# A change to a kernel

A Trainium2 kernel in raw Bass for eight cores. Each change is traced through the code before it is run; then its result is given, and at the end why.

## The inputs

From the reference program:

~~~python
D_MODEL = 1024
BATCH = 32
SEQ = 2048
DEPTH = 2
N_MIXERS = 2
N_MEM = 256
HG_HEADS = 8
HG_DK = D_MODEL // HG_HEADS
HG_DV = D_MODEL // HG_HEADS
D_MIX = HG_HEADS * HG_DV
HG_CHUNK = 16
CONV_WIDTH = 3
XA_HEADS = 4
XA_DH = 128
D_XA = XA_HEADS * XA_DH
D_IN = 4 * D_MIX + D_XA
D_CAT = D_MIX + D_XA
N_HGRN = (DEPTH + 1) // 2
N_CONV = DEPTH // 2
DN_ALPHA = (2 * DEPTH) ** 0.25
DN_BETA = (8 * DEPTH) ** -0.25
LN_EPS = 1e-5
RMS_EPS = 1e-5
kernel_name = "hgrn2_shortconv_memxattn_deepnorm_hybrid"
def setup_inputs(seed: int = 0) -> dict:
    key = jax.random.key(seed)
    ks = jax.random.split(key, 14)
    f32 = jnp.float32
    x = jax.random.normal(ks[0], (BATCH, SEQ, D_MODEL), f32)
    mem = jax.random.normal(ks[1], (BATCH, N_MEM, D_MODEL), f32)
    w_in = jax.random.normal(ks[2], (DEPTH, D_MODEL, D_IN), f32) * D_MODEL ** -0.5
    w_out = jax.random.normal(ks[3], (DEPTH, D_CAT, D_MODEL), f32) * (D_CAT ** -0.5 * DN_BETA)
    ln_g = 1.0 + 0.02 * jax.random.normal(ks[4], (DEPTH, D_MODEL), f32)
    ln_b = 0.02 * jax.random.normal(ks[5], (DEPTH, D_MODEL), f32)
    hgrn_lb_logits = 0.1 * jax.random.normal(ks[6], (N_HGRN + 1, D_MIX), f32)
    hgrn_norm_w = 1.0 + 0.02 * jax.random.normal(ks[7], (N_HGRN, HG_DV), f32)
    conv_w = jax.random.normal(ks[8], (N_CONV, CONV_WIDTH, D_MIX), f32) * CONV_WIDTH ** -0.5
    mem_ln_g = 1.0 + 0.02 * jax.random.normal(ks[9], (D_MODEL,), f32)
    mem_ln_b = 0.02 * jax.random.normal(ks[10], (D_MODEL,), f32)
    w_mem_kv = jax.random.normal(ks[11], (D_MODEL, 2 * D_XA), f32) * D_MODEL ** -0.5
    return {"x": x, "mem": mem, "w_in": w_in, "w_out": w_out, "ln_g": ln_g, "ln_b": ln_b,
            "hgrn_lb_logits": hgrn_lb_logits, "hgrn_norm_w": hgrn_norm_w, "conv_w": conv_w,
            "mem_ln_g": mem_ln_g, "mem_ln_b": mem_ln_b, "w_mem_kv": w_mem_kv}
~~~

## The kernel

This version passes the check below. Parts that the changes do not touch are left out, as marked.

~~~python
import numpy as np
from contextlib import ExitStack
import concourse.bass as bass
import concourse.mybir as mybir
from concourse.bass_utils import run_bass_kernel_spmd
F32 = mybir.dt.float32
BF16 = mybir.dt.bfloat16
AF = mybir.ActivationFunctionType
ALU = mybir.AluOpType
D = 1024
DIN = 4608
NMEM = 256
ST = 512
ALPHA = 4.0 ** 0.25
LN_EPS = 1e-5
RMS_EPS = 1e-5
XA_SCALE = 128.0 ** -0.5
NCORES = 8
RING = "ABCD"
BANKS = RING + "EFGH"
NPARTS = 9
NRES = 3
KEYS_BY_DMA = 24
PROBS_BY_DMA = 24
ROWS_BY_DMA = 2
CASTING = 24
CAT_SLOTS = {"h": 12, "x0": 5, "c": 11, "x1": 5}
class Queue:
    def __init__(self, eng):
        self.eng = eng
        self.met = {}
    def wait_ge(self, sem, value):
        if value > self.met.get(sem.name, 0):
            self.eng.wait_ge(sem, value)
            self.met[sem.name] = value
class Fills:
    def __init__(self):
        self.count = {b: 0 for b in BANKS}
        self.number = {}
        self.bank = {}
        self.turn = 0
    def next(self, bank, name):
        if bank is None:
            bank = RING[self.turn % len(RING)]
            self.turn += 1
        self.bank[name] = bank
        self.number[name] = self.count[bank]
        self.count[bank] += 1
        return bank, self.number[name]
SEMS = (
    ["full_" + b for b in BANKS] + ["drained_" + b for b in BANKS]
    + ["consts", "eps", "mhalf", "ident", "fresh", "zero", "params", "affine", "lng0", "lng1", "lbl", "lbp", "convw", "normw", "lbsig"]
    + ["mem_in0", "mem_in1", "mstat", "mvar", "mlog", "mrstd", "mneg", "mnorm", "mscale", "mtb", "ktok", "xtb0", "xtb1"]
    + [f"stage{i}" for i in range(9)] + ["recast", "bounce0", "bounce1", "wo_back0", "wo_back1"] + [f"x_raw{c}" for c in range(8)] + ["x_first0", "x_first1"]
    + [f"{n}{i}" for n in ("part", "back") for i in range(NPARTS)] + [f"wo_load{i}" for i in range(4)]
    + [f"{n}{i}" for n in ("x_res", "stored") for i in range(NRES)] + ["x_in0", "x_in1"]
    + ["lf", "en", "ed", "dgx", "rs", "rsg", "sq", "scan", "rho", "dsub", "carry", "dgd", "rho0", "ktb", "qtb", "ub", "state",
       "halo_in", "halo_out", "cv0", "cv1", "cv2", "mgate", "conv",
       "xmax", "xrec", "xp", "xpt", "lnst", "lnag", "lneps", "lnlog", "lnrstd", "lnc", "lnout", "xbb"]
)
class Kernel:
    def __init__(self, nc, es, nseq, slen):
        self.nc, self.nseq, self.slen = nc, nseq, slen
        self.nsub = slen // ST
        self.nsb = nseq * self.nsub
        self.nunits = 8 * self.nsb
        self.nsteps = self.nunits + 18
        self.sem = {n: es.enter_context(nc.semaphore(n)) for n in SEMS}
        self.fills = Fills()
        self.part_no = {}
        self.read_no = {}
        self.tile_no = {}
        self.tile_of_step = {}
        self.mtiles = 2 * nseq
        self.groups = [(0, 1)] + [(a, min(a + 2, nseq)) for a in range(1, nseq, 2)]
        for s in range(self.nsteps):
            for part in self.parts(s):
                self.part_no[part] = len(self.part_no)
            if s == PROBS_BY_DMA:
                self.by_pe_count = len(self.read_no)
            if self.memory_read(s):
                self.read_no[self.memory_read(s)] = len(self.read_no)
            if self.out_tile(s):
                self.tile_of_step[s] = len(self.tile_no)
                self.tile_no[self.out_tile(s)] = len(self.tile_no)
        self.tiles = list(self.tile_no)
        self.heads_list = list(self.read_no)
        self.part_list = list(self.part_no)
        self.cast_list = []
        begins = {}
        for s in range(self.nsteps):
            begins[s] = len(self.cast_list)
            self.cast_list += self.unit_casts(s) + self.other_casts(s)
        self.cast_no = {part: f for f, part in enumerate(self.cast_list)}
        self.stage_of, self.stage_turn, self.stage_before = [], [], []
        last, turns = {}, {}
        for f in range(len(self.cast_list)):
            if f < begins[8]:
                t = (0, 1, 5, 6, 7, 2, 3, 4)[f % 8]
            elif f < begins[15]:
                t = (0, 5, 6, 7)[f % 4]
            elif f < begins[18]:
                t = (0, 5, 6, 7, 8)[f % 5]
            else:
                t = (0, 1, 7, 8)[f % 4]
            self.stage_of.append(t)
            self.stage_before.append(last.get(t))
            turns[t] = turns.get(t, 0) + 1
            self.stage_turn.append(turns[t])
            last[t] = f
        self.stage_last = last
        self.bounce_after = max(f for f in range(begins[8]) if self.stage_of[f] == 1) + 1
        self.loads_of, self.backs_of = {}, {}
        loads, backs = [0] * NPARTS, [0] * NPARTS
        for part, n in self.part_no.items():
            r = n % NPARTS
            if part not in self.cast_no:
                loads[r] += 1
                self.loads_of[part] = loads[r]
            elif self.goes_back(part):
                backs[r] += 1
                self.backs_of[part] = backs[r]
        self.wo_loads, self.wo_fresh = {}, {}
        loads, layer = 0, 0
        for l, sb, tt in self.tiles:
            if tt == 0:
                self.wo_fresh[l, sb] = l != layer
                loads, layer = loads + (l != layer), l
                self.wo_loads[l, sb] = loads
    def has_unit(self, u):
        return 0 <= u < self.nunits
    def memory_read(self, s):
        it, j = divmod(s, 8)
        l, sb, h = (1, it - 2, j) if j < 4 else (0, it, j - 4)
        return (l, sb, h) if 0 <= sb < self.nsb else None
    def out_tile(self, s):
        it, j = divmod(s, 8)
        l, sb, tt = (1, it - 3, j + 2) if j < 2 else (0, it - 1, j - 2) if j < 6 else (1, it - 2, j - 6)
        return (l, sb, tt) if 0 <= sb < self.nsb else None
    def is_short(self, s):
        return self.has_unit(s) and not self.out_tile(s)
    def memory_parts(self, s):
        if 2 <= s <= 5:
            return [("k", 0, s - 2), ("w", 0, s - 2)]
        if 11 <= s <= 14 and self.nseq > 1:
            return [("k", 1, s - 11), ("w", 1, s - 11)]
        return []
    def part_groups(self, part):
        return range(1, len(self.groups)) if part[1] else (0,)
    def rows_by_pe(self, s):
        tile = self.out_tile(s - 1)
        return tile[1:] if tile and tile[0] == 0 and tile[1] < ROWS_BY_DMA else None
    def group_of(self, sq):
        return (sq + 1) // 2
    def memory_rows(self, s, after=0):
        s -= after
        if s == 0:
            return 1
        if 3 <= s and s - 1 < self.mtiles:
            return s - 1
        return None
    def memory_columns(self, n):
        return self.memT[0][:, :, n * 128:(n + 1) * 128] if n < 2 else self.memT[1][:, :, (n - 2) * 128:(n - 1) * 128]
    def group_columns(self, g):
        a, b = self.groups[g]
        return self.memT[0] if g == 0 else self.memT[1][:, :, (a - 1) * 256:(b - 1) * 256]
    def out_pieces(self, s):
        if 1 <= s < 5:
            return [("o", 0, s - 1)]
        if 5 <= s < 9:
            return [("o", 0, 2 * s - 6), ("o", 0, 2 * s - 5)]
        if 10 <= s < 18:
            n = s - 10
            return [("o", 1, i) for i in range((3 * n + 1) // 2, (3 * n + 4) // 2)]
        return []
    def unit_parts(self, s):
        return [(0, s, a) for a in (1, 0, 3, 2)] if self.has_unit(s) else []
    def other_parts(self, s):
        out = []
        if self.memory_read(s):
            l, sb, h = self.memory_read(s)
            out += [(l, 8 * sb + h, 4)]
        out += self.memory_parts(s)
        if self.has_unit(s - 14):
            out += [(1, s - 14, a) for a in (0, 1, 2, 3)]
        return out
    def parts(self, s):
        return self.unit_parts(s) + self.other_parts(s)
    def is_cast(self, part):
        if part[0] in ("k", "w"):
            return part[1] == 0
        return part[1] < (8 if part[0] else 16)
    def goes_back(self, part):
        return self.is_cast(part) and (part[0] != 0 or part[1] >= 8)
    def home(self, part):
        if part[0] in ("k", "w"):
            return (part[0], 0, part[2])
        return part[0], part[1] % 8 + (0 if part[0] else 8), part[2]
    def unit_casts(self, s):
        return [part for part in self.unit_parts(s) if self.is_cast(part)]
    def other_casts(self, s):
        return self.out_pieces(s) + [part for part in self.other_parts(s) if self.is_cast(part)]
    def ready(self, part):
        if part in self.cast_no:
            return self.sem["recast"], self.cast_no[part] + 1
        return self.sem[f"part{self.part_no[part] % NPARTS}"], 16 * self.loads_of[part]
    def written_back(self, part):
        return self.sem[f"back{self.part_no[part] % NPARTS}"], 16 * self.backs_of[part]
    def full(self, *name):
        f = self.fills
        return self.sem["full_" + f.bank[name]], f.number[name] + 1
    def drained(self, *name):
        f = self.fills
        return self.sem["drained_" + f.bank[name]], f.number[name] + 1
    def drain(self, *name):
        return self.sem["drained_" + self.fills.bank[name]]
    def psum(self, *name):
        return self.bank[self.fills.bank[name]]
    def cat(self, kind, n):
        return self.cats[kind][:, n % CAT_SLOTS[kind], :]
    def sb(self, es, name, shape, dt):
        return es.enter_context(self.nc.sbuf_tensor(name, list(shape), dt))
    def ps(self, es, name, shape, dt):
        return es.enter_context(self.nc.psum_tensor(name, list(shape), dt))
def io_tensors(k):
    nc, nt = k.nc, k.nseq * k.slen
    k.x_d = nc.dram_tensor("x", [nt, D], F32, kind="ExternalInput").ap()
    k.xt_d = nc.dram_tensor("xt", [8, 128, nt], F32, kind="ExternalInput").ap()
    k.mem_d = nc.dram_tensor("mem", [k.nseq * NMEM, D], F32, kind="ExternalInput").ap()
    k.win_d = nc.dram_tensor("w_in", [2, 36, 128, D], F32, kind="ExternalInput").ap()
    k.wout_d = nc.dram_tensor("w_out", [2, 12, 128, D], F32, kind="ExternalInput").ap()
    k.lng_d = nc.dram_tensor("ln_g", [2, D], F32, kind="ExternalInput").ap()
    k.lnb_d = nc.dram_tensor("ln_b", [2, D], F32, kind="ExternalInput").ap()
    k.lbl_d = nc.dram_tensor("hgrn_lb_logits", [128, 2, 8], F32, kind="ExternalInput").ap()
    k.nw_d = nc.dram_tensor("hgrn_norm_w", [128, 1], F32, kind="ExternalInput").ap()
    k.cw_d = nc.dram_tensor("conv_w", [128, 3, 8], F32, kind="ExternalInput").ap()
    k.mg_d = nc.dram_tensor("mem_ln_g", [1, D], F32, kind="ExternalInput").ap()
    k.mb_d = nc.dram_tensor("mem_ln_b", [1, D], F32, kind="ExternalInput").ap()
    k.wkv_d = nc.dram_tensor("w_mem_kv", [8, 128, D], F32, kind="ExternalInput").ap()
    k.y_d = nc.dram_tensor("y", [nt, D], F32, kind="ExternalOutput").ap()
    k.winB = nc.dram_tensor("winB", [2, 36, 128, D], BF16, kind="Internal").ap()
    k.woutB = nc.dram_tensor("woutB", [2, 12, 128, D], BF16, kind="Internal").ap()
    k.wkvB = nc.dram_tensor("wkvB", [8, 128, D], BF16, kind="Internal").ap()
    k.x1_d = nc.dram_tensor("x1", [nt, D], F32, kind="Internal").ap()
def weight_rows(part):
    if part[0] == "o":
        return part
    if part[0] in ("k", "w"):
        return "kv", 0, part[2] + (4 if part[0] == "w" else 0)
    l, u, a = part
    return "in", l, 32 + u % 8 if a == 4 else 4 * (u % 8) + a
def weights_f32(k, part):
    kind, l, row = weight_rows(part)
    return k.wout_d[l, row, :, :] if kind == "o" else k.wkv_d[row, :, :] if kind == "kv" else k.win_d[l, row, :, :]
def weights_bf16(k, part):
    kind, l, row = weight_rows(part)
    return k.woutB[l, row, :, :] if kind == "o" else k.wkvB[row, :, :] if kind == "kv" else k.winB[l, row, :, :]
def tiles(k, es):
    k.ident = k.sb(es, "ident", [128, 128], BF16)
    k.ones = k.sb(es, "ones", [128, 128], BF16)
    k.cmask = k.sb(es, "cmask", [128, 128], F32)
    k.lng = [k.sb(es, f"lng{l}", [128, D], F32) for l in range(2)]
    k.lnb = [k.sb(es, f"lnb{l}", [128, D], F32) for l in range(2)]
    k.KT = k.sb(es, "KT", [128, 4, k.nseq * 256], BF16)
    k.VV = k.sb(es, "VV", [128, 2 * k.nseq, 512], BF16)
    k.lbl = k.sb(es, "lbl", [128, 2, 8], F32)
    k.lbp = k.sb(es, "lbp", [128, 3, 8], F32)
    k.convw = k.sb(es, "convw", [128, 3, 8], F32)
    k.normw = k.sb(es, "normw", [128, 1], F32)
    k.mhalf = k.sb(es, "mhalf", [128, 1], F32)
    k.lneps = k.sb(es, "lneps", [128, 1], F32)
    k.rmseps = k.sb(es, "rmseps", [128, 1], F32)
    k.mstat = k.sb(es, "mstat", [128, 2, 6], F32)
    k.mmv = k.sb(es, "mmv", [128, 4], F32)
    k.wp = [k.sb(es, f"wp{i}", [128, 8, 128], BF16) for i in range(NPARTS)]
    k.xTa = [k.sb(es, f"xTa{i}", [128, 8, ST], BF16) for i in range(2)]
    k.W = [k.sb(es, f"W{h}", [128, 128], F32) for h in range(8)]
    k.bcar = k.sb(es, "bcar", [128, 8], F32)
    k.rho = k.sb(es, "rho", [128, 8, 5], F32)
    k.dg = [k.sb(es, f"dg{i}", [128, 8], F32) for i in range(2)]
    k.halo = k.sb(es, "halo", [128, 8, 2], F32)
    k.lnst = [k.sb(es, f"lnst{i}", [128, 2, 6], F32) for i in range(2)]
    k.lnmv = [k.sb(es, f"lnmv{i}", [128, 6], F32) for i in range(2)]
    k.wo = k.sb(es, "wo", [128, 2, 12, ST], BF16)
    k.xTb = [k.sb(es, f"xTb{i}", [128, 8, ST], BF16) for i in range(2)]
    k.xbb = [k.sb(es, f"xbb{i}", [128, D], BF16) for i in range(2)]
    k.xres = [k.sb(es, f"xres{i}", [128, D], F32) for i in range(NRES)]
    k.cats = {n: k.sb(es, "cat_" + n, [128, CAT_SLOTS[n], ST], BF16) for n in ("h", "x0")}
    late = k.sb(es, "cat_late", [128, CAT_SLOTS["c"] + CAT_SLOTS["x1"], ST], BF16)
    k.cats["c"], k.cats["x1"] = late[:, 0:CAT_SLOTS["c"], :], late[:, CAT_SLOTS["c"]:, :]
    k.stg = k.sb(es, "stg", [128, D], F32)
    k.bounce = [k.lnb[1][:, i * 512:(i + 1) * 512].bitcast(BF16) for i in range(2)]
    k.stage = [k.lng[1][:], k.lnb[1][:]] + [t[:] for t in k.xres]
    k.stage += [k.xTb[1][:, 4 * i:4 * i + 4, :].rearrange("p a f -> p (a f)").bitcast(F32) for i in range(2)] + [k.stg[:]]
    k.stage += [late[:, 7:11, :].rearrange("p a f -> p (a f)").bitcast(F32)]
    k.thf = k.sb(es, "thf", [128, ST], F32)
    k.qf = k.sb(es, "qf", [128, ST], F32)
    k.lf = k.sb(es, "lf", [128, ST], F32)
    k.Dt = k.sb(es, "Dt", [128, ST], F32)
    k.En = k.sb(es, "En", [128, ST], F32)
    k.rs = k.En
    k.gf = [k.sb(es, f"gf{i}", [128, ST], F32) for i in range(2)]
    k.vb = [k.sb(es, f"vb{i}", [128, ST], BF16) for i in range(2)]
    k.qtb = [k.sb(es, f"qtb{i}", [128, ST], BF16) for i in range(2)]
    k.ktb = k.sb(es, "ktb", [128, ST], BF16)
    k.ktok = k.sb(es, "ktok", [128, ST], BF16)
    k.Ab = k.sb(es, "Ab", [128, ST], BF16)
    k.Ub = k.sb(es, "Ub", [128, ST], BF16)
    k.sqb = k.sb(es, "sqb", [128, ST], BF16)
    k.zab = k.sb(es, "zab", [128, 2 * ST], F32)
    k.zaf, k.bcp = k.zab[:, 0:ST], k.zab[:, ST:2 * ST]
    k.ub = k.sb(es, "ub", [128, ST + 2], F32)
    k.sgcv = k.sb(es, "sgcv", [128, 2 * ST], F32)
    k.sg, k.cv = k.sgcv[:, 0:ST], k.sgcv[:, ST:2 * ST]
    k.mlg, k.mlb = k.zab[:, :], k.sgcv[:, :]
    k.mtb = k.ub[:, 0:ST].bitcast(BF16)
    k.memT = [k.xTb[0][:, 0:4, :].rearrange("p a f -> p (a f)").rearrange("p (k f) -> p k f", k=8),
              late[:, 0:12, :].rearrange("p a f -> p (a f)").rearrange("p (k f) -> p k f", k=8)]
    k.mt = [late[:, 12:16, :].rearrange("p a f -> p (a f)").bitcast(F32), k.xTb[0][:, 4:8, :].rearrange("p a f -> p (a f)").bitcast(F32)]
    k.qx = k.sb(es, "qx", [128, ST], BF16)
    k.nmx = k.sb(es, "nmx", [128, 4], F32)
    k.den = k.sb(es, "den", [128, 4], F32)
    k.rden = k.sb(es, "rden", [128, 4], F32)
    k.E = k.sb(es, "E", [128, 4, 256], F32)
    k.P = k.sb(es, "P", [128, 4, 256], BF16)
    k.PT = k.sb(es, "PT", [128, 4, 2, 128], BF16)
    k.xraw = [t[:] for t in (k.thf, k.qf, k.lf, k.Dt, k.En, k.gf[0], k.gf[1])] + [k.E[:, 2:4, :].rearrange("p a m -> p (a m)")]
    k.bank = {b: k.ps(es, "pb" + b, [128, ST], F32) for b in BANKS}
def projection(k, part):
    if part[0] in ("k", "w"):
        return part[0] * 2, part[1] * (k.nseq // 2), part[2]
    l, u, a = part
    if a == 4:
        return ("xq", l, u // 8, u % 8)
    return (("zq", "zf", "v", "zg"), ("za", "zb", "zc", "zs"))[l][a], u
def tensor_program(k, pe):
    T, S, F = k.nc.tensor, k.sem, k.fills
    def open_bank(b, *name):
        b, n = F.next(b, name)
        pe.wait_ge(S["drained_" + b], n)
        return k.bank[b], S["full_" + b]
    def weights(part):
        pe.wait_ge(*k.ready(part))
        return k.wp[k.part_no[part] % NPARTS]
    def project(part, xT):
        p, full = open_bank(None, *projection(k, part))
        wp = weights(part)
        for kc in range(8):
            if part == (0, 0, 1):
                pe.wait_ge(S[f"x_first{kc % 2}"], kc // 2 + 1)
            mm = T.matmul(p[:], lhsT=wp[:, kc, :], rhs=xT[:, kc, :], start=(kc == 0), stop=(kc == 7))
        mm.then_inc(full, 1)
    def project_rows(part, xT):
        p, full = open_bank(None, *projection(k, part))
        wp = weights(part)
        for c in range(4):
            cs = slice(c * 128, (c + 1) * 128)
            for kc in range(8):
                mm = T.matmul(p[:, cs], lhsT=xT[:, kc, cs], rhs=wp[:, kc, :], start=(kc == 0), stop=(kc == 7))
        mm.then_inc(full, 1)
    def memory_transposes(n):
        p, full = open_bank("E", "mt", n)
        pe.wait_ge(S["ident"], 1)
        pe.wait_ge(S["mtb"], n + 1)
        pb = p[:].bitcast(BF16).rearrange("p (k t) -> p k t", k=8)
        for kc in range(8):
            mm = T.transpose(out=pb[:, kc, :], in_=k.mtb[:, kc * 128:(kc + 1) * 128], identity=k.ident[:])
        mm.then_inc(full, 1)
    def memory_keys(part):
        wp = weights(part)
        for g in k.part_groups(part):
            cols = k.group_columns(g)
            n = cols.shape[2]
            p, full = open_bank(None, "kk", g, part[2])
            pe.wait_ge(*k.drained("mt", 2 * k.groups[g][1] - 1))
            for kc in range(8):
                mm = T.matmul(p[:, 0:n], lhsT=wp[:, kc, :], rhs=cols[:, kc, :], start=(kc == 0), stop=(kc == 7))
            mm.then_inc(full, 1)
    def memory_values(part):
        wp = weights(part)
        for g in k.part_groups(part):
            cols = k.group_columns(g)
            p, full = open_bank(None, "ww", g, part[2])
            pe.wait_ge(*k.drained("mt", 2 * k.groups[g][1] - 1))
            for mc in range(cols.shape[2] // 128):
                cs = slice(mc * 128, (mc + 1) * 128)
                for kc in range(8):
                    mm = T.matmul(p[:, cs], lhsT=cols[:, kc, cs], rhs=wp[:, kc, :], start=(kc == 0), stop=(kc == 7))
            mm.then_inc(full, 1)
    def unit_scores(u):
        pe.wait_ge(S["ktb"], u + 1)
        if u < KEYS_BY_DMA:
            p, full = open_bank("E", "kt", u)
            pb = p[:].bitcast(BF16)
            for c in range(4):
                cs = slice(c * 128, (c + 1) * 128)
                mm = T.transpose(out=pb[:, cs], in_=k.ktb[:, cs], identity=k.ident[:])
            mm.then_inc(full, 1)
# ... lines 399 to 404 left out
    def unit_state(u):
        p, full = open_bank("G", "ds", u)
        if u < KEYS_BY_DMA:
            pe.wait_ge(*k.drained("kt", u))
        else:
            pe.wait_ge(S["ktok"], 16 * (u - KEYS_BY_DMA + 1))
        pe.wait_ge(*k.drained("v", u))
        for c in range(4):
            cs = slice(c * 128, (c + 1) * 128)
            mm = T.matmul(p[:, cs], lhsT=k.ktok[:, cs], rhs=k.vb[u % 2][:, cs], start=True, stop=True)
        mm.then_inc(full, 1)
    def unit_out(u):
        p, full = open_bank("H", "o", u)
        pe.wait_ge(*k.drained("sc", u))
        pe.wait_ge(S["ub"], 4 * u + 4)
        for c in range(4):
            cs = slice(c * 128, (c + 1) * 128)
            T.matmul(p[:, cs], lhsT=k.vb[u % 2][:, cs], rhs=k.Ab[:, cs], start=True, stop=False)
            mm = T.matmul(p[:, cs], lhsT=k.Ub[:, cs], rhs=k.qtb[u % 2][:, cs], start=False, stop=True)
        mm.then_inc(full, 1)
    def unit_square_sums(u):
        pe.wait_ge(S["zero"], 1)
        p, full = open_bank("G", "ss", u)
        pe.wait_ge(S["sq"], u + 1)
        T.matmul(p[:], lhsT=k.ones[:], rhs=k.sqb[:], start=True, stop=True).then_inc(full, 1)
    def read_scores(l, sb, h):
        pe.wait_ge(*k.drained("xq", l, sb, h))
        sq = sb // k.nsub
        pe.wait_ge(*k.drained("kk", k.group_of(sq), h))
        for half, b in enumerate("FG"):
            p, full = open_bank(b, "xs", l, sb, h, half)
            for i in range(2):
                tt = 2 * half + i
                mm = T.matmul(p[:, i * 256:(i + 1) * 256], lhsT=k.qx[:, tt * 128:(tt + 1) * 128], rhs=k.KT[:, h, sq * 256:(sq + 1) * 256], start=True, stop=True)
            mm.then_inc(full, 1)
    def read_transposes(l, sb, h):
        p, full = open_bank("E", "pt", l, sb, h)
        pe.wait_ge(S["xp"], k.read_no[l, sb, h] + 1)
        pb = p[:].bitcast(BF16).rearrange("p (b t) -> p b t", b=8)
        for b in range(8):
            mm = T.transpose(out=pb[:, b, :], in_=k.P[:, b // 2, b % 2 * 128:(b % 2 + 1) * 128], identity=k.ident[:])
        mm.then_inc(full, 1)
    def read_values(l, sb, h):
        n = k.read_no[l, sb, h]
        sq = sb // k.nsub
        p, full = open_bank("E", "xv", l, sb, h)
        pe.wait_ge(*k.drained("ww", k.group_of(sq), h))
        if n < k.by_pe_count:
            pe.wait_ge(*k.drained("pt", l, sb, h))
        else:
            pe.wait_ge(S["xpt"], 16 * (n - k.by_pe_count + 1))
        for mc in range(2):
            mm = T.matmul(p[:].rearrange("p (a t) -> p a t", a=4), lhsT=k.VV[:, 2 * sq + mc, h * 128:(h + 1) * 128], rhs=k.PT[:, :, mc, :], start=(mc == 0), stop=(mc == 1))
        mm.then_inc(full, 1)
# ... lines 459 to 471 left out
    def transposes(sb, tt):
        p, full = open_bank("E", "yt", sb, tt)
        pe.wait_ge(S["xbb"], 4 * sb + tt + 1)
        pb = p[:].bitcast(BF16).rearrange("p (k t) -> p k t", k=8)
        for kc in range(8):
            mm = T.transpose(out=pb[:, kc, :], in_=k.xbb[tt % 2][:, kc * 128:(kc + 1) * 128], identity=k.ident[:])
        mm.then_inc(full, 1)
    def conv_part(v, a):
        if v % 8 == 0 and a == 0:
            if v // 8 < ROWS_BY_DMA:
                pe.wait_ge(*k.drained("yt", v // 8, 3))
            else:
                for i in range(2):
                    pe.wait_ge(S[f"xtb{i}"], 16 * 2 * (v // 8 + 1 - ROWS_BY_DMA))
        project((1, v, a), k.xTb[v // 8 % 2])
    def memory_projections(s):
        for part in k.memory_parts(s):
            if part[0] == "k":
                memory_keys(part)
            else:
                memory_values(part)
# ... lines 493 to 550 left out
def scalar_program(k, act):
    A, S = k.nc.scalar, k.sem
# ... lines 553 to 557 left out
    def memory_rstd(n):
        act.wait_ge(S["eps"], 1)
        act.wait_ge(S["mvar"], n + 1)
        A.activation(out=k.mmv[:, 1:2], in_=k.mmv[:, 1:2], func=AF.Ln, bias=k.lneps[:, 0:1]).then_inc(S["mlog"], 1)
        act.wait_ge(S["mlog"], n + 1)
        A.activation(out=k.mmv[:, 2:3], in_=k.mmv[:, 1:2], func=AF.Exp, scale=-0.5).then_inc(S["mrstd"], 1)
    def row_rstd(l, sb, tt):
        n = k.tile_no[l, sb, tt]
        mv = k.lnmv[n % 2]
        act.wait_ge(S["lneps"], n + 1)
        A.activation(out=mv[:, 2:3], in_=mv[:, 1:2], func=AF.Ln).then_inc(S["lnlog"], 1)
        act.wait_ge(S["lnlog"], n + 1)
        A.activation(out=mv[:, 2:3], in_=mv[:, 2:3], func=AF.Exp, scale=-0.5).then_inc(S["lnrstd"], 1)
    def memory_norm(n):
        act.wait_ge(S["mneg"], n + 1)
        A.activation(out=k.mt[n % 2], in_=k.mt[n % 2], func=AF.Identity, scale=k.mmv[:, 2:3], bias=k.mmv[:, 3:4]).then_inc(S["mnorm"], 1)
    def memory_columns(n):
        act.wait_ge(*k.full("mt", n))
        pb = k.psum("mt", n)[:].bitcast(BF16).rearrange("p (k t) -> p k t", k=8)
        A.copy(out=k.memory_columns(n), in_=pb).then_inc(k.drain("mt", n), 1)
    def memory_keys(g, h):
        a, b = k.groups[g]
        act.wait_ge(*k.full("kk", g, h))
        A.copy(out=k.KT[:, h, 256 * a:256 * b], in_=k.psum("kk", g, h)[:, 0:256 * (b - a)]).then_inc(k.drain("kk", g, h), 1)
    def memory_values(g, h):
        a, b = k.groups[g]
        act.wait_ge(*k.full("ww", g, h))
        A.copy(out=k.VV[:, 2 * a:2 * b, h * 128:(h + 1) * 128], in_=k.psum("ww", g, h)[:, 0:256 * (b - a)].rearrange("p (m f) -> p m f", f=128)).then_inc(k.drain("ww", g, h), 1)
    def unit_forget(u):
        act.wait_ge(S["ktb"], u)
        act.wait_ge(*k.full("zf", u))
        A.activation(out=k.thf[:], in_=k.psum("zf", u)[:], func=AF.Tanh, scale=0.5).then_inc(k.drain("zf", u), 1)
    def unit_query(u):
        act.wait_ge(S["qtb"], u)
        act.wait_ge(*k.full("zq", u))
        A.activation(out=k.qf[:], in_=k.psum("zq", u)[:], func=AF.Silu).then_inc(k.drain("zq", u), 1)
    def unit_gate(u):
        if u >= 2:
            act.wait_ge(*k.drained("o", u - 2))
        act.wait_ge(*k.full("zg", u))
        A.activation(out=k.gf[u % 2][:], in_=k.psum("zg", u)[:], func=AF.Silu).then_inc(k.drain("zg", u), 1)
    def unit_log(u):
        h = u % 8
        act.wait_ge(S["lbp"], 3)
        act.wait_ge(S["carry"], u)
        act.wait_ge(*k.drained("zf", u))
        A.activation(out=k.lf[:], in_=k.thf[:], func=AF.Ln, scale=k.lbp[:, 0, h:h + 1], bias=k.lbp[:, 1, h:h + 1]).then_inc(S["lf"], 1)
    def unit_value(u):
        if u >= 2:
            act.wait_ge(*k.full("o", u - 2))
        act.wait_ge(*k.full("v", u))
        A.copy(out=k.vb[u % 2][:], in_=k.psum("v", u)[:]).then_inc(k.drain("v", u), 1)
    def unit_decay(u):
        dg = k.dg[u % 2]
        act.wait_ge(S["ktb"], u)
        if u >= 2:
            act.wait_ge(*k.drained("o", u - 2))
        act.wait_ge(S["dsub"], u + 1)
        A.activation(out=k.En[:], in_=k.Dt[:], func=AF.Exp, scale=-1.0).then_inc(S["en"], 1)
        act.wait_ge(S["en"], u + 1)
        A.activation(out=k.Dt[:], in_=k.Dt[:], func=AF.Exp).then_inc(S["ed"], 1)
        act.wait_ge(S["dgd"], u + 1)
        A.activation(out=dg[:, 4:8], in_=dg[:, 0:4], func=AF.Exp).then_inc(S["dgx"], 1)
    def unit_squares(u):
        if u >= 1:
            act.wait_ge(*k.full("ss", u - 1))
        act.wait_ge(*k.full("o", u))
        A.activation(out=k.sqb[:], in_=k.psum("o", u)[:], func=AF.Square).then_inc(S["sq"], 1)
    def unit_rms(u):
        if u >= 1:
            act.wait_ge(*k.drained("o", u - 1))
        act.wait_ge(*k.full("ss", u))
        act.wait_ge(S["zero"], 1)
        act.wait_ge(S["ktb"], min(u + 2, k.nunits))
        A.activation(out=k.rs[:], in_=k.psum("ss", u)[:], func=AF.Ln, scale=1.0 / 128.0, bias=k.rmseps[:, 0:1]).then_inc(k.drain("ss", u), 1)
        act.wait_ge(*k.drained("ss", u))
        A.activation(out=k.rs[:], in_=k.rs[:], func=AF.Exp, scale=-0.5).then_inc(S["rs"], 1)
    def read_query(l, sb, h):
        n = k.read_no[l, sb, h]
        if n >= 1:
            act.wait_ge(*k.full("xs", *k.heads_list[n - 1], 1))
        act.wait_ge(*k.full("xq", l, sb, h))
        A.activation(out=k.qx[:], in_=k.psum("xq", l, sb, h)[:], func=AF.Copy, scale=XA_SCALE).then_inc(k.drain("xq", l, sb, h), 1)
    def read_exp(l, sb, h):
        n = k.read_no[l, sb, h]
        act.wait_ge(S["xmax"], 2 * n + 2)
        act.wait_ge(S["xrec"], n)
        act.wait_ge(S["xp"], n)
        act.wait_ge(S["ident"], 1)
        for tt in range(4):
            name = ("xs", l, sb, h, tt // 2)
            op = A.activation(out=k.E[:, tt, :], in_=k.psum(*name)[:, tt % 2 * 256:(tt % 2 + 1) * 256], func=AF.Exp, bias=k.nmx[:, tt:tt + 1], accum_out=k.den[:, tt:tt + 1])
            if tt % 2:
                op.then_inc(k.drain(*name), 1)
    def read_probs(l, sb, h):
        n = k.read_no[l, sb, h]
        if n > k.by_pe_count:
            act.wait_ge(S["xpt"], 16 * (n - k.by_pe_count))
        elif n >= 1:
            act.wait_ge(*k.full("pt", *k.heads_list[n - 1]))
        act.wait_ge(S["xrec"], n + 1)
        for tt in range(4):
            op = A.activation(out=k.P[:, tt, :], in_=k.E[:, tt, :], func=AF.Copy, scale=k.rden[:, tt:tt + 1])
        op.then_inc(S["xp"], 1)
    def read_out(l, sb, h):
        kind, n = ("x0", "x1")[l], 4 * sb + h
        old = n - CAT_SLOTS[kind]
        if old >= 0:
            act.wait_ge(*k.full("y", l, old // 4, 3, 1))
        elif l == 1:
            act.wait_ge(*k.full("ww", len(k.groups) - 1, 3))
        act.wait_ge(*k.full("xv", l, sb, h))
        A.copy(out=k.cat(kind, n), in_=k.psum("xv", l, sb, h)[:]).then_inc(k.drain("xv", l, sb, h), 1)
    def row_cast(l, sb, tt):
        old = 4 * sb + tt - 2
        if old >= 4 * ROWS_BY_DMA:
            act.wait_ge(S[f"xtb{tt % 2}"], 16 * ((old - 4 * ROWS_BY_DMA) // 2 + 1))
        elif old >= 0:
            act.wait_ge(*k.full("yt", old // 4, old % 4))
        n = k.tile_no[l, sb, tt]
        act.wait_ge(S["lnout"], n + 1)
        A.copy(out=k.xbb[tt % 2][:], in_=k.xres[n % NRES][:]).then_inc(S["xbb"], 1)
    def conv_a(v):
        act.wait_ge(S["mtb"], k.mtiles)
        act.wait_ge(S["mgate"], v)
        act.wait_ge(*k.full("za", v))
        A.copy(out=k.zaf[:], in_=k.psum("za", v)[:]).then_inc(k.drain("za", v), 1)
    def conv_b(v):
        if v >= 1:
            act.wait_ge(*k.drained("zc", v - 1))
        act.wait_ge(*k.full("zb", v))
        A.copy(out=k.bcp[:], in_=k.psum("zb", v)[:]).then_inc(k.drain("zb", v), 1)
    def conv_gate(v):
        act.wait_ge(S["conv"], v)
        act.wait_ge(*k.full("zs", v))
        A.activation(out=k.sg[:], in_=k.psum("zs", v)[:], func=AF.Silu).then_inc(k.drain("zs", v), 1)
    def conv_tap2(v):
        c = v % 8
        act.wait_ge(S["convw"], 16)
        act.wait_ge(S["conv"], v)
        act.wait_ge(*k.drained("zc", v))
        A.activation(out=k.cv[:], in_=k.ub[:, 2:ST + 2], func=AF.Copy, scale=k.convw[:, 2, c:c + 1]).then_inc(S["cv0"], 1)
# ... lines 700 to 728 left out
        for part in k.memory_parts(s):
# ... lines 730 to 752 left out
def vector_program(k, dve):
    V, S = k.nc.vector, k.sem
# ... lines 755 to 760 left out
    def memory_stats(n):
        dve.wait_ge(S[f"mem_in{n % 2}"], 16 * (n // 2 + 1))
        dve.wait_ge(S["mnorm"], n)
        for hf in range(2):
            V.bn_stats(out=k.mstat[:, hf, :], in_=k.mt[n % 2][:, hf * 512:(hf + 1) * 512]).then_inc(S["mstat"], 1)
        dve.wait_ge(S["mstat"], 2 * n + 2)
        V.bn_aggr(out=k.mmv[:, 0:2], in_=k.mstat[:].rearrange("p a b -> p (a b)")).then_inc(S["mvar"], 1)
    def memory_shift(n):
        dve.wait_ge(S["mrstd"], n + 1)
        V.scalar_tensor_tensor(out=k.mmv[:, 3:4], in0=k.mmv[:, 0:1], scalar=-1.0, in1=k.mmv[:, 2:3], op0=ALU.mult, op1=ALU.mult).then_inc(S["mneg"], 1)
    def memory_affine(n):
        mt = k.mt[n % 2]
        dve.wait_ge(S["mnorm"], n + 1)
        dve.wait_ge(S["affine"], 32)
        V.tensor_tensor(out=mt, in0=mt, in1=k.mlg, op=ALU.mult).then_inc(S["mscale"], 1)
        dve.wait_ge(S["mscale"], n + 1)
        if n >= 1:
            dve.wait_ge(*k.full("mt", n - 1))
        V.tensor_tensor(out=k.mtb, in0=mt, in1=k.mlb, op=ALU.add).then_inc(S["mtb"], 1)
# ... lines 780 to 789 left out
    def begins(u):
        return u // 8 % k.nsub == 0
    def closes(u):
        return u // 8 % k.nsub == k.nsub - 1
    def feature_major(sb, tt):
        if sb == 0:
            dve.wait_ge(*k.full("ww", 0, 3))
            dve.wait_ge(S["mtb"], k.mtiles)
        else:
            for t in (5, 6):
                dve.wait_ge(S["recast"], k.stage_last[t] + 1)
        dve.wait_ge(*k.full("yt", sb, tt))
        pb = k.psum("yt", sb, tt)[:].bitcast(BF16).rearrange("p (k t) -> p k t", k=8)
        V.tensor_copy(k.xTb[sb][:, :, tt * 128:(tt + 1) * 128], pb).then_inc(k.drain("yt", sb, tt), 1)
    def unit_scores(u):
        if u < KEYS_BY_DMA:
            if u >= 1:
                dve.wait_ge(*k.full("ds", u - 1))
            dve.wait_ge(*k.full("kt", u))
            V.tensor_copy(k.ktok[:], k.psum("kt", u)[:].bitcast(BF16)[:, 0:ST]).then_inc(k.drain("kt", u), 1)
        if u >= 1:
            dve.wait_ge(*k.full("o", u - 1))
        dve.wait_ge(*k.full("sc", u))
        dve.wait_ge(S["ident"], 1)
        V.tensor_tensor(out=k.Ab[:].rearrange("p (c t) -> p c t", c=4), in0=k.psum("sc", u)[:].rearrange("p (c t) -> p c t", c=4),
                        in1=k.cmask[:].unsqueeze(1).to_broadcast([128, 4, 128]), op=ALU.mult).then_inc(k.drain("sc", u), 1)
# ... lines 816 to 864 left out
    def unit_out(u):
        dve.wait_ge(S["rs"], u + 1)
        dve.wait_ge(*k.drained("zg", u))
        V.tensor_tensor(out=k.rs[:], in0=k.rs[:], in1=k.gf[u % 2][:], op=ALU.mult).then_inc(S["rsg"], 1)
        dve.wait_ge(S["rsg"], u + 1)
        dve.wait_ge(S["normw"], 16)
        old = u - CAT_SLOTS["h"]
        if old >= 0:
            dve.wait_ge(*k.full("y", 0, old // 8, 3, 1))
        dve.wait_ge(S["sq"], u + 1)
        V.scalar_tensor_tensor(out=k.cat("h", u), in0=k.psum("o", u)[:], scalar=k.normw[:, 0:1], in1=k.rs[:], op0=ALU.mult, op1=ALU.mult).then_inc(k.drain("o", u), 1)
    def memory_done():
        dve.wait_ge(*k.full("ww", len(k.groups) - 1, 3))
    def read_max(l, sb, h):
        n = k.read_no[l, sb, h]
        if n >= 1:
            dve.wait_ge(*k.drained("xs", *k.heads_list[n - 1], 1))
        for half in range(2):
            name = ("xs", l, sb, h, half)
            dve.wait_ge(*k.full(*name))
            V.tensor_reduce(out=k.nmx[:, 2 * half:2 * half + 2], in_=k.psum(*name)[:].rearrange("p (t m) -> p t m", t=2), axis=mybir.AxisListType.X, op=ALU.max, negate=True).then_inc(S["xmax"], 1)
    def read_reciprocal(l, sb, h):
        n = k.read_no[l, sb, h]
        dve.wait_ge(S["xp"], n)
        dve.wait_ge(*k.drained("xs", l, sb, h, 1))
        V.reciprocal(out=k.rden[:], in_=k.den[:]).then_inc(S["xrec"], 1)
    def read_columns(l, sb, h):
        n = k.read_no[l, sb, h]
        if n >= 1:
            dve.wait_ge(*k.full("xv", *k.heads_list[n - 1]))
        dve.wait_ge(*k.full("pt", l, sb, h))
        V.tensor_copy(k.PT[:].rearrange("p a b t -> p (a b t)"), k.psum("pt", l, sb, h)[:].bitcast(BF16)).then_inc(k.drain("pt", l, sb, h), 1)
# ... lines 897 to 910 left out
    def normalise(l, sb, tt):
        n = k.tile_no[l, sb, tt]
        xr, mv = k.xres[n % NRES], k.lnmv[n % 2]
        dve.wait_ge(S[f"lng{l}"], 32)
        V.scalar_tensor_tensor(out=xr[:], in0=xr[:], scalar=mv[:, 0:1], in1=k.lng[l][:], op0=ALU.subtract, op1=ALU.mult).then_inc(S["lnc"], 1)
        dve.wait_ge(S["lnc"], n + 1)
        dve.wait_ge(S["lnrstd"], n + 1)
        V.scalar_tensor_tensor(out=xr[:], in0=xr[:], scalar=mv[:, 2:3], in1=k.lnb[l][:], op0=ALU.mult, op1=ALU.add).then_inc(S["lnout"], 1)
    def conv_product(v):
        dve.wait_ge(S["cv0"], v)
        dve.wait_ge(S["halo_out"], v)
        dve.wait_ge(S["halo_in"], v + 1)
        dve.wait_ge(*k.drained("zb", v))
        dve.wait_ge(*k.full("zc", v))
        V.tensor_tensor(out=k.ub[:, 2:ST + 2], in0=k.psum("zc", v)[:], in1=k.bcp[:], op=ALU.mult).then_inc(k.drain("zc", v), 1)
    def conv_taps(v):
        c = v % 8
        dve.wait_ge(*k.drained("zc", v))
        dve.wait_ge(S["cv0"], v + 1)
        V.scalar_tensor_tensor(out=k.cv[:], in0=k.ub[:, 1:ST + 1], scalar=k.convw[:, 1, c:c + 1], in1=k.cv[:], op0=ALU.mult, op1=ALU.add).then_inc(S["cv1"], 1)
        dve.wait_ge(S["cv1"], v + 1)
        V.scalar_tensor_tensor(out=k.cv[:], in0=k.ub[:, 0:ST], scalar=k.convw[:, 0, c:c + 1], in1=k.cv[:], op0=ALU.mult, op1=ALU.add).then_inc(S["cv2"], 1)
    def conv_out(v):
        dve.wait_ge(S["cv2"], v + 1)
        dve.wait_ge(S["mgate"], v + 1)
        old = v - CAT_SLOTS["c"]
        if old >= 0:
            dve.wait_ge(*k.full("y", 1, old // 8, 3, 1))
        else:
            memory_done()
            if v >= 7:
                dve.wait_ge(S["recast"], k.stage_last[8] + 1)
        V.tensor_tensor(out=k.cat("c", v), in0=k.sg[:], in1=k.cv[:], op=ALU.mult).then_inc(S["conv"], 1)
# ... lines 944 to 983 left out
def pool_program(k, pool):
    P, S = k.nc.gpsimd, k.sem
    def load_x(sb):
        if sb >= 2:
            pool.wait_ge(*k.full("v", 8 * (sb - 2) + 7))
            pool.wait_ge(*k.full("xq", 0, sb - 2, 3))
        P.dma_start(out=k.xTa[sb % 2][:], in_=k.xt_d[:, :, sb * ST:(sb + 1) * ST].rearrange("k p t -> p k t")).then_inc(S[f"x_in{sb % 2}"], 16)
    def rstd(tile):
        n = k.tile_no[tile]
        mv = k.lnmv[n % 2]
        pool.wait_ge(S["mhalf"], 1)
        pool.wait_ge(S["lneps"], n + 1)
        P.tensor_tensor(out=mv[:, 2:3], in0=mv[:, 1:2], in1=k.mhalf[:], op=ALU.pow).then_inc(S["lnrstd"], 1)
    def halo_in(v):
        pool.wait_ge(*k.full("mt", k.mtiles - 1))
        pool.wait_ge(S["cv2"], v)
        if v // 8 % k.nsub == 0:
            P.memset(k.ub[:, 0:2], 0.0).then_inc(S["halo_in"], 1)
        else:
            pool.wait_ge(S["halo_out"], v - 7)
            P.tensor_copy(k.ub[:, 0:2], k.halo[:, v % 8, :]).then_inc(S["halo_in"], 1)
    def halo_out(v):
        pool.wait_ge(*k.drained("zc", v))
        pool.wait_ge(S["halo_in"], v + 1)
        P.tensor_copy(k.halo[:, v % 8, :], k.ub[:, ST:ST + 2]).then_inc(S["halo_out"], 1)
    def gate(v):
        pool.wait_ge(*k.drained("za", v))
        pool.wait_ge(*k.drained("zs", v))
        P.tensor_tensor(out=k.sg[:], in0=k.zaf[:], in1=k.sg[:], op=ALU.mult).then_inc(S["mgate"], 1)
# ... lines 1013 to 1035 left out
    for part in first[:2]:
# ... lines 1037 to 1041 left out
    for part in first[2:]:
# ... lines 1043 to 1057 left out
        for part in k.other_casts(s):
# ... lines 1059 to 1061 left out
        for part in k.unit_casts(s + 1):
# ... lines 1063 to 1067 left out
def sync_program(k, sp):
    Y, S = k.nc.sync, k.sem
# ... lines 1070 to 1083 left out
    def write_back(upto):
        for f in range(done["casts"], upto):
            part = k.cast_list[f]
            if part[:2] == ("o", 1):
                sp.wait_ge(S["recast"], f + 1)
                Y.dma_start(out=weights_bf16(k, part), in_=k.bounce[part[2] % 2]).then_inc(S[f"bounce{part[2] % 2}"], 16)
            elif part[0] != "o" and k.goes_back(part):
                sp.wait_ge(S["recast"], f + 1)
                n = k.part_no[part]
                Y.dma_start(out=weights_bf16(k, part), in_=k.wp[n % NPARTS][:].rearrange("p k j -> p (k j)")).then_inc(S[f"back{n % NPARTS}"], 16)
        done["casts"] = max(upto, done["casts"])
    def load_part(part):
        n = k.part_no[part]
        sp.wait_ge(*k.written_back(k.home(part)))
        old = k.part_list[n - NPARTS]
        sp.wait_ge(*k.full(*projection(k, old)))
        if k.goes_back(old):
            sp.wait_ge(*k.written_back(old))
        Y.dma_start(out=k.wp[n % NPARTS][:].rearrange("p k j -> p (k j)"), in_=weights_bf16(k, part)).then_inc(S[f"part{n % NPARTS}"], 16)
    def write_back_out(half, g):
        rows = slice(6 * half + 3 * g, 6 * half + 3 * g + 3)
        sp.wait_ge(S["recast"], k.cast_no["o", 0, 6 * half + 5] + 1)
        Y.dma_start(out=k.woutB[0, rows, :, :].rearrange("q p f -> p q f"), in_=k.wo[:, half, 6 * g:6 * g + 6, :].rearrange("p (q k) f -> p q (k f)", q=3)).then_inc(S[f"wo_back{half}"], 16)
    def load_out(l, sb, half):
        sp.wait_ge(*k.full("y", *k.tiles[k.tile_no[l, sb, 0] - 1], half))
        sp.wait_ge(S[f"wo_back{half}"], 32)
        for i in range(2):
            sp.wait_ge(S[f"bounce{i}"], 16 * 6)
        for g in range(2):
            rows = slice(6 * half + 3 * g, 6 * half + 3 * g + 3)
            Y.dma_start(out=k.wo[:, half, 6 * g:6 * g + 6, :].rearrange("p (q k) f -> p q (k f)", q=3), in_=k.woutB[l, rows, :, :].rearrange("q p f -> p q f")).then_inc(S[f"wo_load{half * 2 + g}"], 16)
# ... lines 1115 to 1128 left out
    def store_rows(l, sb, tt):
        n = k.tile_no[l, sb, tt]
        rows = slice(sb * ST + tt * 128, sb * ST + (tt + 1) * 128)
        sp.wait_ge(S["lnout"], n + 1)
        Y.dma_start(out=(k.y_d if l else k.x1_d)[rows, :], in_=k.xres[n % NRES][:]).then_inc(S[f"stored{n % NRES}"], 16)
    def load_memory(n):
        if n >= 2:
            sp.wait_ge(S["mtb"], n - 1)
        Y.dma_start(out=k.mt[n % 2], in_=k.mem_d[n * 128:(n + 1) * 128, :]).then_inc(S[f"mem_in{n % 2}"], 16)
    def transpose_keys(u):
        sp.wait_ge(S["ktb"], u + 1)
        sp.wait_ge(*k.full("ds", u - 1))
        Y.dma_start_transpose(out=k.ktok[:].rearrange("p (c f) -> p c f", c=4), in_=k.ktb[:]).then_inc(S["ktok"], 16)
    def transpose_probs(l, sb, h):
        n = k.read_no[l, sb, h]
        sp.wait_ge(S["xp"], n + 1)
        sp.wait_ge(*k.full("xv", *k.heads_list[n - 1]))
        Y.dma_start_transpose(out=k.PT[:].rearrange("p a b t -> p (a b) t"), in_=k.P[:].rearrange("p a m -> p (a m)")).then_inc(S["xpt"], 16)
    def transpose_rows(sb, tt):
        sp.wait_ge(*k.full("zs", 8 * sb - 9))
        sp.wait_ge(*k.full("xq", 1, sb - 2, 3))
        sp.wait_ge(S["xbb"], 4 * sb + tt + 1)
        Y.dma_start_transpose(out=k.xTb[sb % 2][:, :, tt * 128:(tt + 1) * 128], in_=k.xbb[tt % 2][:]).then_inc(S[f"xtb{tt % 2}"], 16)
    def load_norm(l):
        Y.dma_start(out=k.lng[l][:], in_=k.lng_d[l:l + 1, :].partition_broadcast(128)).then_inc(S[f"lng{l}"], 16)
        Y.dma_start(out=k.lnb[l][:], in_=k.lnb_d[l:l + 1, :].partition_broadcast(128)).then_inc(S[f"lng{l}"], 16)
    def load_affine():
        Y.dma_start(out=k.mlg, in_=k.mg_d[0:1, :].partition_broadcast(128)).then_inc(S["affine"], 16)
        Y.dma_start(out=k.mlb, in_=k.mb_d[0:1, :].partition_broadcast(128)).then_inc(S["affine"], 16)
# ... lines 1158 to 1164 left out
    for part in k.unit_casts(0)[1:]:
        stage(part)
    load_affine()
    for s in range(k.nsteps + 2):
# ... lines 1169 to 1172 left out
        for part in k.unit_parts(s):
            if not k.is_cast(part):
                load_part(part)
            elif s > 0:
# ... lines 1177 to 1179 left out
        for part in k.other_casts(s):
            stage(part)
        if k.other_casts(s - 1) or k.unit_casts(s):
            write_back(k.cast_no[(k.unit_casts(s) or k.other_casts(s - 1))[-1]] + 1)
        before = k.out_tile(s - 2)
        if before and before[0] == 0 and ROWS_BY_DMA <= before[1] and before[2] < 3:
            transpose_rows(*before[1:])
        loads = [part for part in k.other_parts(s) if not k.is_cast(part)]
        if k.memory_read(s):
            for part in loads[:1]:
# ... lines 1190 to 1195 left out
        for part in loads[:min(2, max(0, len(loads) - 1))]:
# ... lines 1197 to 1199 left out
        for part in loads[2:max(2, len(loads) - 1)]:
# ... lines 1201 to 1203 left out
        for part in loads[-1:]:
            load_part(part)
        before = k.out_tile(s - 1)
# ... lines 1207 to 1235 left out
_NC_CACHE = {}
def _layout_w_in(w):
    wk = w.reshape(2, 8, 128, DIN)
    mix = wk[..., :4096].reshape(2, 8, 128, 4, 8, 128).transpose(0, 4, 3, 2, 1, 5).reshape(2, 32, 128, D)
    xa = wk[..., 4096:].reshape(2, 8, 128, 4, 128).transpose(0, 3, 2, 1, 4).reshape(2, 4, 128, D)
    return np.ascontiguousarray(np.concatenate([mix, xa], axis=1))
def _layout_w_out(w):
    wk = w.reshape(2, 6, 2, 128, 2, ST).transpose(0, 4, 1, 3, 2, 5)
    return np.ascontiguousarray(wk.reshape(2, 12, 128, D))
def _layout_w_kv(w):
    return np.ascontiguousarray(w.reshape(8, 128, 8, 128).transpose(2, 1, 0, 3).reshape(8, 128, D))
def _columns(v):
    return np.ascontiguousarray(v.reshape(-1, 8, 128).transpose(2, 0, 1))
# ... lines 1249 to 1280 left out
~~~

## The check

Each version is built for the chip and then run in the instruction-level simulator with its race detector on. The run must end, and the outputs must be finite and agree with the reference within bounds. A version can fail by a data race, a semaphore race, a deadlock, NaN or inf, wrong values, a read of memory that it has not written, or a refusal by the build. The simulator fills memory that was never written with NaN and refuses most reads of bytes that still belong to an earlier tile. The race detector takes semaphore waits and drains, with what follows from them, as order. Queue order serves between TensorE's matmuls and transposes, except in the row-tile case below; on another engine it does not order a compute instruction's write after an earlier compute instruction's read, whatever the distance. It also counts as data races, when nothing orders them, two engines on one PSUM bank and 32-partition quadrant, reads included; two matmuls from different row tiles of one tiling mode into one bank and quadrant; and two Pool instructions in which different Q7 cores both read or both write the same 16 partitions, the cores being counted from each operand's start partition. A wait on an engine's compute instruction covers its earlier compute instructions. Most reads of SBUF or PSUM bytes last written under another tensor's name are refused, padding included.

## Change 1, to the kernel above

~~~diff
--- before.py
+++ after.py
@@ -24,6 +24,7 @@
 PROBS_BY_DMA = 24
 ROWS_BY_DMA = 2
 CASTING = 24
+EARLY_BACK = 4
 CAT_SLOTS = {"h": 12, "x0": 5, "c": 11, "x1": 5}
 class Queue:
     def __init__(self, eng):
@@ -189,13 +190,13 @@
     def is_cast(self, part):
         if part[0] in ("k", "w"):
             return part[1] == 0
-        return part[1] < (8 if part[0] else 16)
+        return part[1] < (8 if part[0] else 8 + EARLY_BACK)
     def goes_back(self, part):
-        return self.is_cast(part) and (part[0] != 0 or part[1] >= 8)
+        return self.is_cast(part) and (part[0] != 0 or part[1] >= EARLY_BACK)
     def home(self, part):
         if part[0] in ("k", "w"):
             return (part[0], 0, part[2])
-        return part[0], part[1] % 8 + (0 if part[0] else 8), part[2]
+        return part[0], part[1] % 8 + (8 if part[0] == 0 and part[1] % 8 < EARLY_BACK else 0), part[2]
     def unit_casts(self, s):
         return [part for part in self.unit_parts(s) if self.is_cast(part)]
     def other_casts(self, s):
~~~

### Trace

**1. Hunks, in order.**
- Hunk 1 adds `EARLY_BACK = 4`.
- Hunk 2, `is_cast`: the layer-0 bound drops from 16 to 12, so `(0,12..15,a)` become loads. It feeds `cast_list`, the stage turns, `loads_of` and `ready`.
- Hunk 2, `goes_back`: the layer-0 bound drops from 8 to 4, so units 4..7 are now written to `winB`. It touches `back{i}` and `backs_of`.
- Hunk 2, `home`: residues 0..3 map to unit 8+r and residues 4..7 to unit r.

**2. Is every home written back?** Layer 0 casts units 0..11, and 4..11 go back. Unit 12 has home 4, unit 16 has home 8, unit 20 has home 4. Query parts (a=4) have residues 0..3: `(0,16,4)` has home `(0,8,4)`, cast at step 12 and sent back. Layer 1 keeps `part[1] % 8`, all cast and sent back. Each home has a `backs_of` entry, and `weight_rows` names the same row for part and home. That closes.

**3. Do the stage buffers keep their bounds?** `stage_last`, `stage_before` and `begins` are recomputed from the new list. Stages 5 and 6 are used only for `f < begins[18]`, and `feature_major` for block 1 waits on `stage_last[t] + 1`. Stage 8 is covered in `conv_out` by `stage_last[8] + 1`. The bodies of `stage` and `cast` are left out, so their own waits are not judged.

**4. Part counts per step** (nseq 4, 16 blocks, 128 units).
- Step 10: 4 parts.
- Step 11: 4 unit + 2 memory = 6.
- Steps 12 and 13: 4 + query 1 + 2 = 7 each.
- Step 14: 4 + `(0,10,4)` + `(k,1,3)`,`(w,1,3)` + `(1,0,0..3)` = 11.
- Step 15: 4 + 1 + 4 = 9.

The slot is n % 9, and `load_part` takes `old = k.part_list[n - NPARTS]`.

**5. Can the new unit loads wait for a write-back that the sync queue has not yet issued?** Within a step the sync program runs `for part in k.unit_parts(s): if not k.is_cast(part): load_part(part)`, then the stagings, then `write_back(k.cast_no[(k.unit_casts(s) or k.other_casts(s - 1))[-1]] + 1)`. `load_part` contains `if k.goes_back(old): sp.wait_ge(*k.written_back(old))`. The printed increments of `back{i}` sit only in `write_back`, on this same queue.

Step 12: the olds are step 10's indices 1..3 and `(0,11,1)`. Step 11 ran `write_back` through `unit_casts(11)[-1]`, so all are issued. Fine.

Step 13: the olds are `(k,1,0)`, `(w,1,0)`, `(0,12,1)`, `(0,12,0)`. None goes back.

Step 14: the olds are `(k,1,2)`-style loads from step 13? Correction: step 13 has 7 parts, so n-9 starts at step 12's indices 5 and 6, `(k,1,1)` and `(w,1,1)`, followed by `(0,13,1)` and `(0,13,0)`. None goes back.

**6. Step 15.** Step 14 has 11 parts, so the olds are its indices 2..5. Its order is `(0,14,1)`, `(0,14,0)`, `(0,14,3)`, `(0,14,2)`, `(0,10,4)`, `(k,1,3)`, and so on. Unit order is a = 1, 0, 3, 2:
- `(0,15,1)` replaces `(0,14,3)`: no back.
- `(0,15,0)` replaces `(0,14,2)`: no back.
- `(0,15,3)` replaces `(0,10,4)`: cast (10 < 12) and `goes_back` (10 >= 4).

So this load waits for the write-back of `(0,10,4)`. That part is in `other_casts(14)`. At step 14 `unit_casts(14)` is empty, so the printed `write_back` call stops at `other_casts(13)[-1]`. The first printed call whose bound takes it in is step 15's, bounded by `other_casts(14)[-1]`, which comes after the unit loads. The sync queue therefore waits for a DMA that it would issue itself later.

**7. Could another increment satisfy that wait?** `backs_of` counts the write-backs of that slot in part order, and `written_back` asks for 16 times the count including this one. Earlier write-backs give 16 less. No other printed engine code increments `back{i}`. The lines before the unit loop at each step and the tail of the loop are left out; the printed `write_back` call's bound is the only one visible.

**8. Why did the earlier form avoid this?** Unit 15 was cast, so no `load_part` ran ahead at step 15. The first unit loads came at step 16, where step 15's nine parts put `(0,15,a)` as the olds, already covered by step 15's call through `unit_casts(15)[-1]`.

**9. Other places.** Step 14's `(w,1,3)` replaces `(0,9,4)`; step 14's call covers `other_casts(13)` before those loads. Step 13's `(w,1,1)`-type load replaces `(0,8,4)`, likewise covered. The extra write-backs of units 4..7 follow `recast` in order of f; the overwrite side lies in `cast`, left out.

**10. Weighing.** The self-wait at step 15 depends on no timing. A missing overwrite wait is only a possibility in unseen code. The forecast is a deadlock: the sync queue stops at the load of `(0,15,3)`, then the tensor queue stops for its weights.

Verdict before the run: it deadlocks (chance of passing: 6 in 100).

### Result

The version deadlocked.

~~~text
DeadlockException: Deadlock detected!
simulate(): machine quiescent with 5 timeline(s) still parked — deadlock:
  Core 0: SP waits for an instruction of its own.
  Core 0: SP is stuck at I-42750 (EventSemaphore, just before kernel.py:1103): back8 (Sem185) is 64 and must be >= 80. SP I-42756 (DMACopy, kernel.py:1094) would add 16, but comes 6 instructions after this wait, on the same engine.
  Core 0: PE is stuck at I-2305 (EventSemaphore, just before kernel.py:352): part8 (Sem176) is 32 and must be >= 48. SP I-42751 (DMACopy, kernel.py:1103) would add 16, but comes 1 instruction after I-42750, where SP is stuck; 119 more instructions would add to it.
  Core 0: ACT is stuck at I-24191 (EventSemaphore, just before kernel.py:599): full_B (Sem101) is 26 and must be >= 27. PE I-2313 (Matmult, kernel.py:352) would add 1, but comes 8 instructions after I-2305, where PE is stuck; 331 more instructions would add to it.
  Core 0: DVE is stuck at I-31386 (EventSemaphore, just before kernel.py:832): full_G (Sem106) is 35 and must be >= 36. PE I-2319 (Matmult, kernel.py:415) would add 1, but comes 14 instructions after I-2305, where PE is stuck; 348 more instructions would add to it.
  Core 0: PL is stuck at I-40902 (EventSemaphore, just before kernel.py:1032): stage6 (Sem150) is 256 and must be >= 272. SP I-42764 (DMACopy, kernel.py:1084) would add 16, but comes 14 instructions after I-42750, where SP is stuck; 3 more instructions would add to it.
~~~

## Trying a fix

Step 6: SP waits at line 1103 for `back8` 80 while it holds 64; `(0,10,4)` is part 80, slot 8, and `(0,15,3)` part 89. The write-back, line 1094, follows on SP. A repair can issue it before the wait; `load_part` covers every such load.

~~~diff
--- before.py
+++ after.py
@@ -1100,4 +1100,5 @@
         sp.wait_ge(*k.full(*projection(k, old)))
         if k.goes_back(old):
+            write_back(k.cast_no[old] + 1)
             sp.wait_ge(*k.written_back(old))
         Y.dma_start(out=k.wp[n % NPARTS][:].rearrange("p k j -> p (k j)"), in_=weights_bf16(k, part)).then_inc(S[f"part{n % NPARTS}"], 16)
~~~

`write_back` now sends `(0,10,4)`, cast 82, before the wait, and `done` keeps it from being sent twice. It asks for `recast` 83; its staging was issued at step 14, and Pool already waits for a seventeenth fill of `stage6`, which belongs to cast 87, so it should be met. The left-out cast and staging code could still hide a missing wait for units 4 to 7 or a second deadlock, but later steps look regular. Chance of passing: 85 in 100.

The patched version passed the check.

The pass confirms that issuing the write-back of `(0, 10, 4)` ahead of its wait ends the deadlock, and that nothing it hid fails the check; the patched version was not run on a chip. The patch cures the fault and keeps the whole change. It moves that write-back alone, because `write_back` goes through the list in order from `done["casts"]`, 82 here. SP had already met its `recast` wait before the load of `(0, 15, 3)`. A `write_back` call ahead of the unit loads is another place to mend, untested.

## Why change 1 failed

The rule comes from the code and the message: a queue cannot pass a wait that only its own later instruction meets.

Before the change, units up to 15 were cast, so step 15 had no unit loads ahead of its `write_back` call.

A chip would hang too; the Trainium skill's page on debugging hangs lists unsatisfiable semaphore waits as a cause.

The trace in hindsight. The forecast was right, by the real cause. Step 6 decided it, with step 7 excluding another increment.

Step 9 is false in one name: "`(w,1,1)`-type load replaces `(0,8,4)`". The load is `("w", 1, 2)`, part 75, over part 66; its conclusion that the write-back is already issued holds.

The result settles step 7's doubt about left-out lines in the sync loop: none supplies the increment earlier. Steps 3 and 9 leave the bodies of `stage` and `cast` unjudged. The failing run stopped in step 15 and did not settle them; the patched version ran to the end and passed, so within this check those bodies hold for the new cast list and the write-backs of units 4 to 7.

To carry over. When a change moves parts between cast-and-write-back and load, number the parts modulo the slot count. For each load that waits for the write-back of the slot's previous part, check that this write-back can be issued without the load's queue passing that wait. If the same queue issues it, it must come before the wait, above all where a long step makes the previous part fall in the step just before.
